# A change to a kernel

A Trainium2 kernel in raw Bass. Each change is traced through the code before it is run; then its result is given, and at the end why.

## The inputs

From the reference program:

~~~python
D_MODEL = 1024
BATCH = 1
SEQ = 512
DEPTH = 1
HEAD_DIM = 64
MIX_WIDTH = D_MODEL
NSA_HEADS = MIX_WIDTH // 2 // HEAD_DIM
NSA_KV_HEADS = 2
SWA_HEADS = MIX_WIDTH // 2 // HEAD_DIM
SWA_KV_HEADS = 2
CMP_BLOCK = 32
CMP_STRIDE = 16
CMP_HIDDEN = 256
SEL_BLOCK = 64
SEL_TOPK = 16
SEL_Q_CHUNK = 64
NSA_WINDOW = 512
SWA_WINDOW = 128
BAND_BLOCK = 128
N_NSA_BRANCHES = 3
D_FF = 2816
NORM_EPS = 1e-6
NEG_INF = -1e30
FORCE_SCORE = 1e9
ATTN_SCALE = HEAD_DIM ** -0.5
PROJ_SPLITS = (NSA_HEADS * HEAD_DIM, 2 * N_NSA_BRANCHES * NSA_KV_HEADS * HEAD_DIM, N_NSA_BRANCHES * NSA_HEADS, SWA_HEADS * HEAD_DIM, 2 * SWA_KV_HEADS * HEAD_DIM)
PROJ_WIDTH = sum(PROJ_SPLITS)
DEPTH_2 = 2
CHUNK = 64
LEFT_CHUNKS = 8
BAND_CHUNKS = LEFT_CHUNKS + 1
BAND = BAND_CHUNKS * CHUNK
MIX_WIDTH_2 = D_MODEL
RWKV_WIDTH = MIX_WIDTH_2 // 2
ATT_WIDTH = MIX_WIDTH_2 - RWKV_WIDTH
RWKV_HEADS = RWKV_WIDTH // HEAD_DIM
ATT_HEADS = ATT_WIDTH // HEAD_DIM
DECAY_LORA = 64
AAA_LORA = 64
GATE_LORA = 128
def setup_inputs(seed=0):
    out = dict(first_inputs(seed))
    for name, value in second_inputs(seed + 1).items():
        if name != "x":
            out[name + "_2"] = value
    return out
def setup_inputs(seed=0):
    import zlib
    import numpy as np
    out = dict(_drawn_inputs(seed))
    spreads = {}
    factors = {'cmp_k_pos': 3.849,
     'cmp_k_b1': 64.0,
     'cmp_v_b1': 8.0,
     'swa_sinks': 2.908,
     'l0_a0_2': 3.654,
     'l0_k_k_2': 11.519,
     'l0_lnx_b_2': 6.613,
     'l1_pw1_b_2': 7.057,
     'l1_dw_b_2': 3.859,
     'l1_ln_b_2': 7.562,
     'l1_pw2_b_2': 4.779}
    for name, (base, spread) in spreads.items():
        noise = np.random.default_rng([zlib.crc32(name.encode()), seed]).standard_normal(out[name].shape)
        drawn = base * np.exp(spread * noise) if base else spread * noise
        out[name] = jnp.asarray(drawn.astype(out[name].dtype))
    for name, factor in factors.items():
        out[name] = (out[name] * factor).astype(out[name].dtype)
    return out
~~~

## The kernel

This version passes the check below. Parts that the changes do not touch are left out, as marked.

~~~python
from contextlib import ExitStack
import numpy as np
import concourse.bass as bass
from concourse import mybir
F32 = mybir.dt.float32
F32R = mybir.dt.float32r
BF16 = mybir.dt.bfloat16
ALU = mybir.AluOpType
ACT = mybir.ActivationFunctionType
P = 128
T = 512
D = 1024
KD = D // P
TT = T // P
HD = 64
KU = 8
RING = 4
# ... lines 18 to 24 left out
    at, base = 0, {}
# ... lines 26 to 34 left out
        base[name] = at
# ... lines 36 to 57 left out
def stream_load(sp, c):
    def load(u, slot):
        sp.dma_start(c.w_raw[:, slot], c.weights[u]).then_inc(c.s_raw[slot], 16)
# ... lines 61 to 69 left out
def stream_high(act, c, u, slot, turn, width=KU):
    act.wait_ge(c.s_raw[slot], turn * 16 + 16)
# ... lines 72 to 76 left out
def stream_low(pool, c, first, end, width=KU):
    def low(u, slot):
        pool.wait_ge(c.s_hi, u + 1)
        pool.tensor_tensor(c.w_lo[:, slot, 0:width], c.w_raw[:, slot, 0:width], c.w_hi[:, slot, 0:width].bitcast(F32),
                           ALU.subtract).then_inc(c.s_lo, 1)
    turns = (end - first) // RING
    if turns > 0:
        with pool.Fori(0, turns) as i:
            for s in range(RING):
                low(i * RING + (first + s), (first + s) % RING)
    for u in range(first + turns * RING, end):
        low(u, u % RING)
def split_products(pe, c, out, slot, rhs_hi, rhs_lo, kts, k0=0, start=True, stop=True, before=None, cols=P):
    for k in kts:
        if before is not None:
            before(k)
        hi, lo = c.w_hi[:, slot, k, 0:cols], c.w_lo[:, slot, k, 0:cols]
        first, last = start and k == kts[0], stop and k == kts[-1]
        pe.matmul(out, hi, rhs_hi(k0 + k), start=first, stop=False)
        pe.matmul(out, hi, rhs_lo(k0 + k), start=False, stop=False)
        mm = pe.matmul(out, lo, rhs_hi(k0 + k), start=False, stop=last)
    return mm
def first_units(pe, c, u, rhs_hi, rhs_lo, before, between=None, count=2):
    pe.wait_ge(c.s_lo, u + count)
    pe.wait_ge(c.s_evac, u + START + count - RING)
    for k in range(KU):
        before(k)
# ... lines 104 to 159 left out
def first_low(pool, c):
    half = KU // 2
# ... lines 162 to 166 left out
    stream_low(pool, c, 1, 2)
# ... lines 168 to 171 left out
    half = KU // 2
# ... lines 173 to 201 left out
def token_values_pe(pe, c, bank, values):
    for t in range(TT):
        mm = pe.matmul(c.ps[:, bank, t * P:t * P + P], values[:, t:t + 1].broadcast_to([P, P]), c.ident[:],
# ... lines 205 to 249 left out
def renorm_dve(dve, c, k):
    dve.scalar_tensor_tensor(out=c.x[:, k], in0=c.x[:, k], scalar=c.column("final_norm", k), in1=c.rstd[:],
                             op0=ALU.mult, op1=ALU.mult).then_inc(c.s_xr, 1)
def up_pe(pe, c, base, units, xn_ready, first):
    hi, lo = (lambda k: c.xn_hi[:, k]), (lambda k: c.xn_lo[:, k])
    def turn(i, slots):
        for s in slots:
            u, slot = base + s, (base + s) % RING
            pe.wait_ge(c.s_lo, i * RING + (u + 1))
            pe.wait_ge(c.s_evac, i * RING + (u + START + 1 - RING))
            split_products(pe, c, c.ps[:, slot], slot, hi, lo, range(KD)).then_inc(c.s_pe, 1)
    if base == 0:
        input_units_pe(pe, c)
        turn(0, range(2, RING))
    elif first is not None:
        first_units(pe, c, base, hi, lo, lambda k: pe.wait_ge(c.s_xn, xn_ready + k + 1), first)
        turn(0, range(2, RING))
    with pe.Fori(0 if first is None else 1, units // RING) as i:
        turn(i, range(RING))
# ... lines 269 to 295 left out
def down_pe(pe, c, base, nk, hi, lo, ready, together=0):
    per = -(-nk // KU)
    def turn(i, slots, ready):
        for s in slots:
            u, g = base + s, s % per
            bank = (u - g) % RING
            pe.wait_ge(c.s_lo, i * RING + (u + 1))
            if g == 0:
                pe.wait_ge(c.s_evac, i * RING + (u + START + 1 - RING))
            split_products(pe, c, c.ps[:, bank], u % RING, lambda k: hi[:, k], lambda k: lo[:, k],
                           range(min(KU, nk - g * KU)), k0=g * KU, start=g == 0, stop=g == per - 1,
                           before=(lambda k: ready(g * KU + k)) if ready is not None and s < per else None,
                           ).then_inc(c.s_pe, 1)
    if together:
        first_units(pe, c, base, lambda k: hi[:, k], lambda k: lo[:, k], ready, count=together)
        turn(0, range(together, RING), None)
    with pe.Fori(1 if together else 0, KD * per // RING) as i:
        turn(i, range(RING), None if together else ready)
# ... lines 314 to 318 left out
def layer_end_act(act, c, base, nk, i, gain=None, gain_sq=None, kept=None, ahead=RING - 1):
# ... lines 320 to 351 left out
def layer_end_dve(dve, c, base, nk, i, coef, scaled_base=None, gain=None, gain_sq=None, bias=None):
# ... lines 353 to 403 left out
    def __init__(self, kind, q, k_hi, k_lo, v, side, tile, bias, biased, prepare=None, start=-3e38,
                 table_used=None, sink=None, gate=None, row_mask=None, opens=False, closes=False, pair_done=False,
                 o_before=0):
        self.kind, self.side, self.tile = kind, side, tile
        self.q, self.k_hi, self.k_lo, self.v = q, k_hi, k_lo, v
        self.bias, self.biased, self.prepare, self.start = bias, biased, prepare, start
# ... lines 410 to 441 left out
def half_rows(side):
    return slice(side * HD, side * HD + HD)
def attention_steps_pe(pe, c, a, passes):
    n_banks = passes_before(passes)
    def scores(n):
# ... lines 447 to 449 left out
        for i in range(TT):
            if n >= 1:
                pe.wait_ge(a.s_max, TT * (n - 1) + max(i, 1) + 1)
            width = p.kind.width[i] if p.kind is BLOCKS else max(p.kind.width[i], 256)
            out = score_tile(c, i, width)
            keys = slice(p.kind.first[i] * P, p.kind.first[i] * P + width)
# ... lines 456 to 458 left out
    def turn(n):
        p = passes[n]
        for bank in range(len(p.kind.banks)):
            if n >= 1:
                pe.wait_ge(a.s_low, n_banks[n - 1] + min(bank + 1, len(passes[n - 1].kind.banks)))
            for key, b, col, q0, q1 in p.kind.turned:
                if b != bank:
                    continue
                for i in range(q0, q1):
                    pe.wait_ge(a.s_scaled, TT * n + i + 1)
                    at = at_column(p.kind, i) + (key - p.kind.first[i]) * P
                    mm = pe.matmul(c.ps[0:p.kind.rows, T_BANK + bank, col + (i - q0) * P:col + (i - q0) * P + P],
                                   a.p[:, n % 3, at:at + p.kind.rows], a.diagonal[:, n % 2, i], start=True, stop=True)
            mm.then_inc(a.s_turned, 1)
    def values(n):
        p = passes[n]
        out = c.ps[:, O_BANK + p.side]
        if p.opens and p.o_before > 0:
            pe.wait_ge(a.s_osum, p.o_before)
        first = p.opens
        for x, (key, b, col, q0, q1) in enumerate(p.kind.turned):
            pe.wait_ge(a.s_low, n_banks[n] + b + 1)
            w = slice(b * 512 + col, b * 512 + col + (q1 - q0) * P)
            rows = slice(0, p.kind.rows)
            for w_part in (a.pt_hi, a.pt_lo):
                mm = pe.matmul(out[:, q0 * P:q1 * P], p.v(key), w_part[rows, n % 2, w], start=first,
                               stop=p.closes and x == len(p.kind.turned) - 1 and w_part is a.pt_lo, skip_group_check=True)
                first = False
        mm.then_inc(a.s_values, 1)
    return scores, turn, values
def attention_pe(pe, c, a, passes):
    scores, turn, values = attention_steps_pe(pe, c, a, passes)
    scores(0)
    scores(1)
    for n in range(-1, len(passes)):
        scores(n + 3)
        if n + 1 < len(passes):
            turn(n + 1)
        if n >= 0:
            values(n)
def attention_steps_act(act, c, a, passes):
    n_banks = passes_before(passes)
    def softmax(n):
# ... lines 502 to 505 left out
        for i in range(TT):
            at = slice(at_column(p.kind, i), at_column(p.kind, i) + p.kind.width[i])
# ... lines 508 to 511 left out
    def high(n):
        p = passes[n]
        for b, width in enumerate(p.kind.banks):
# ... lines 515 to 541 left out
def attention_steps_dve(dve, c, a, passes):
    n_banks = passes_before(passes)
    steps = scale_steps(passes)
    def maxima(n):
# ... lines 546 to 549 left out
        for i in range(TT):
            dve.wait_ge(a.s_scores, TT * n + max(i, 1) + 1)
            at = slice(at_column(p.kind, i), at_column(p.kind, i) + p.kind.width[i])
            dve.tensor_tensor_reduce(out=a.p[:, n % 3, at], in0=score_tile(c, i, p.kind.width[i]),
                                     in1=p.bias(i), scale=1.0, scalar=p.start, op0=ALU.add, op1=ALU.max,
                                     accum_out=a.maxima[:, n % 2, i:i + 1]).then_inc(a.s_max, 1)
        dve.wait_ge(a.s_max, TT * n + TT)
# ... lines 557 to 576 left out
    def low(n):
        p = passes[n]
        for b, width in enumerate(p.kind.banks):
            dve.wait_ge(a.s_high, n_banks[n] + b + 1)
            at = slice(b * 512, b * 512 + width)
# ... lines 582 to 607 left out
def attention_steps_pool(pool, c, a, passes):
    n_banks = passes_before(passes)
    steps = scale_steps(passes)
    def prepare(n):
        if n < len(passes) and passes[n].prepare is not None:
            passes[n].prepare(pool)
    def diagonal(n):
        pool.wait_ge(a.s_scale, steps[n + 1])
        if n >= 2:
            pool.wait_ge(a.s_turned, n_banks[n - 1])
        for i in range(0, TT, 2):
            pool.tensor_tensor(a.diagonal[:, n % 2, i:i + 2], c.ident[:].unsqueeze(1).broadcast_to([P, 2, P]),
                               a.scale[:, n % 2, i:i + 2].unsqueeze(2).broadcast_to([P, 2, P]), ALU.mult).then_inc(a.s_scaled, 2)
# ... lines 621 to 629 left out
    return prepare, diagonal, outputs
def attention_pool(pool, c, a, passes):
    prepare, diagonal, outputs = attention_steps_pool(pool, c, a, passes)
    prepare(0)
    prepare(1)
    for n in range(-1, len(passes)):
        if n + 1 < len(passes):
            diagonal(n + 1)
# ... lines 638 to 641 left out
def attention_buffers(c, sb, sem, tag, o_hi=None, o_lo=None, o32=None, pt=None):
# ... lines 643 to 645 left out
    a.diagonal = c.y[:, 0:2].rearrange("p a (t n) -> p a t n", n=P)
# ... lines 647 to 659 left out
def attention_view(a, o32, sem, tag):
    b = Parts()
    b.o_hi, b.o_lo, b.o32 = a.o_hi, a.o_lo, o32
    b.p, b.diagonal, b.pt_hi, b.pt_lo, b.moved, b.whole = a.p, a.diagonal, a.pt_hi, a.pt_lo, a.moved, a.whole
# ... lines 664 to 666 left out
def attention_semaphores(a, sem, tag):
    a.s_scores = sem(tag + "s_scores")
    a.s_max = sem(tag + "s_max")
# ... lines 670 to 691 left out
def mixer_units():
    order = list(MIX_TILES[:7])
    compression = [(q, half) for q in range(4) for half in range(2)]
    for x, name in enumerate(MIX_TILES[7:]):
# ... lines 696 to 719 left out
def stacked_high(act, ps, q, k, done):
    for side in range(2):
# ... lines 722 to 724 left out
        else:
            for rows in (slice(0, HD), slice(HD, P)):
                act.activation(k[rows, side], src, ACT.Copy).then_inc(done, 1)
def stacked_low(dve, ps, q, k_hi, k_lo, high, before, evac):
    for side in range(2):
        src = ps[side * HD:side * HD + HD]
        if q is not None:
            dve.wait_ge(high, before + side + 1)
            op = dve.tensor_tensor(q[HD:P, side], src, q[0:HD, side].bitcast(F32), ALU.subtract)
        else:
            dve.wait_ge(high, before + 2 * side + 2)
            for rows in (slice(0, HD), slice(HD, P)):
                op = dve.tensor_tensor(k_lo[rows, side], src, k_hi[0:HD, side].bitcast(F32), ALU.subtract)
    op.then_inc(evac, 1)
# ... lines 739 to 744 left out
def mixer_passes(c, a, m):
    passes = []
# ... lines 747 to 749 left out
    for x, (tile, side) in enumerate(order):
        h = tile + 4 * side
        both = dict(side=side, tile=tile, q=m.q[:, 2 * tile + side])
        gate = lambda b, h=h: m.gates[:, :, 3 * h + b]
        slot = x % 2
        def prepare(pool, h=h, slot=slot, x=x):
            if x >= 2:
                pool.wait_ge(a.s_max, TT * (3 * x - 3))
            else:
                pool.wait_ge(*((m.s_unit, 1) if x == 0 else (m.s_gates, 1)))
            pool.tensor_scalar(m.bias_cmp[:, slot], c.dist_cmp[:], -SLOPES[h] / SCALE, None, ALU.mult).then_inc(a.s_bias, 1)
            pool.tensor_scalar(m.bias[slot][:], c.dist[:], -SLOPES[h] / SCALE, None, ALU.mult).then_inc(a.s_bias, 1)
# ... lines 762 to 769 left out
    for x, (tile, side) in enumerate(order):
        h = tile + 4 * side
        slot = x % 2
        def prepare(pool, h=h, slot=slot, x=x):
            pool.wait_ge(a.s_max, TT * (21, 24)[x] if x < 2 else TT * (24 + x - 1))
            pool.tensor_scalar(m.bias[slot][:, 0:2 * P], c.dist_local[:], -SLOPES[h] / SCALE, None,
                               ALU.mult).then_inc(a.s_bias, 1)
# ... lines 777 to 782 left out
def mixer_in_pe(pe, c, m, base, xn_ready):
    first_units(pe, c, base, lambda k: c.xn_hi[:, k], lambda k: c.xn_lo[:, k],
                    lambda k: pe.wait_ge(c.s_xn, xn_ready + k + 1), lambda: norm_pe(pe, c, 1))
    for j, name in enumerate(MIX_UNITS):
# ... lines 787 to 808 left out
        mm = pe.transpose(c.ps[:, 3, t * 24:t * 24 + 24], m.sig[0:24, t * P:t * P + P], c.ident[0:24, 0:24])
# ... lines 810 to 824 left out
def mixer_in_act(act, c, m, base):
    for j, name in enumerate(MIX_UNITS):
# ... lines 827 to 839 left out
        if name in MIX_SPLIT:
            x = MIX_SPLIT.index(name)
            stacked_high(act, c.ps[:, u % RING], m.q[:, 2 * x:2 * x + 2] if x < 8 else None,
                         m.k_hi[:, 2 * x - 16:2 * x - 14] if x >= 8 else None, m.s_mhi)
# ... lines 844 to 856 left out
def mixer_in_dve(dve, c, m, base):
# ... lines 858 to 863 left out
    for j, name in enumerate(MIX_UNITS):
# ... lines 865 to 870 left out
        unit = c.ps[:, u % RING]
        if name in ("vs", "vw", "vb"):
            dve.tensor_tensor(c.y[:, MIX_TILES.index(name) - 13], unit, c.rs[:], ALU.mult).then_inc(m.s_unit, 1)
        elif name == "gate":
            dve.tensor_tensor(unit[0:24], unit[0:24], c.rs[0:24], ALU.mult).then_inc(m.s_unit, 1)
        else:
            dve.tensor_tensor(unit, unit, c.rs[:], ALU.mult).then_inc(m.s_unit, 1)
        dve.wait_ge(m.s_unit, MIX_TILES.index(name) + 1)
        if name in ("kc", "vc"):
            pos = COL["cmp_k_pos" if j == 0 else "cmp_v_pos"]
            for g in range(2):
                for odd in range(2):
                    rows = slice(odd * HD, odd * HD + HD)
# ... lines 884 to 892 left out
        elif name in MIX_SPLIT:
            x = MIX_SPLIT.index(name)
            before = 2 * x if x < 8 else 16 + 4 * (x - 8)
            if x < 8:
                stacked_low(dve, c.ps[:, u % RING], m.q[:, 2 * x:2 * x + 2], None, None, m.s_mhi, before, c.s_evac)
            else:
                k = slice(2 * x - 16, 2 * x - 14)
                stacked_low(dve, c.ps[:, u % RING], None, m.k_hi[:, k], m.k_lo[:, k], m.s_mhi, before, c.s_evac)
# ... lines 901 to 915 left out
    stacked_low(dve, c.ps[:, 4, 0:32], None, m.kc_hi, m.kc_lo, m.s_kchi, 0, m.s_vlo)
# ... lines 917 to 922 left out
def mixer_tensors(c, sb, sem):
# ... lines 924 to 948 left out
    m.s_mhi = sem("m" + "s_mhi")
    return m
MAX_REL = 128
def att_tensors(c, sb, sem):
# ... lines 953 to 959 left out
    m.s_mhi = sem("t" + "s_mhi")
# ... lines 961 to 967 left out
    passes = []
# ... lines 969 to 972 left out
        def prepare(pool, slot=slot, n=4 * half + x):
            pool.wait_ge(m.s_table[slot], 16 * (half + 1))
            pool.tensor_scalar(m.bias[:, slot], m.bias[:, slot], 1.0 / SCALE, None, ALU.mult).then_inc(m.s_biased, 1)
            pool.wait_ge(m.s_biased, 2 * n + 1)
            pool.memset(m.bias[0:HD, slot, T - HD:T], -1e31).then_inc(m.s_biased, 1)
# ... lines 978 to 986 left out
ATT_UNITS = ("k01", "k23", "v0", "q01", "q23", "v1")
def att_base(half):
    return BASE["rwkv_in"] + len(ATT_UNITS) * half
def att_bank(half, j):
    if j >= 4:
        return (4, 7)[j - 4]
    return (att_base(0) + j) % RING if half == 0 else j
def att_pe(pe, c, a, m, half, passes, previous, following):
    scores, turn, values = attention_steps_pe(pe, c, a, passes)
    base = att_base(half)
    def unit(j, first=0, end=KD):
        if first == 0:
            pe.wait_ge(c.s_lo, base + j + 1)
        mm = split_products(pe, c, c.ps[:, att_bank(half, j)], (base + j) % RING, lambda k: c.xn_hi[:, k],
                            lambda k: c.xn_lo[:, k], range(first, end), start=first == 0, stop=end == KD)
        if end == KD:
            mm.then_inc(c.s_pe, 1)
    def turn_values(v, rows, bank, evacuated):
        pe.wait_ge(c.s_evac, evacuated + START)
        for t in range(TT):
            mm = pe.transpose(c.ps[:, bank, t * P:t * P + P], rows[:, t * P:t * P + P], c.ident[:])
        mm.then_inc(m.s_vt, 1)
    if half == 0:
        first_units(pe, c, base, lambda k: c.xn_hi[:, k], lambda k: c.xn_lo[:, k],
                    lambda k: pe.wait_ge(c.s_xn, 3 * KD + k + 1), lambda: norm_both_pe(pe, c, 3))
        for j in (2, 3):
            pe.wait_ge(c.s_evac, base + j + START + 1 - RING)
            unit(j)
# ... lines 1015 to 1032 stand in the diff
    pe.wait_ge(m.s_vlo, 2 * half + 1)
    values(0)
# ... lines 1035 to 1045 stand in the diff
        if first == 0:
            pe.wait_ge(c.s_lo, u + 1)
            pe.wait_ge(c.s_evac, u + START - 1)
        mm = split_products(pe, c, c.ps[:, bank], u % RING, lambda k: c.xn_hi[:, k], lambda k: c.xn_lo[:, k],
                            range(first, end), start=first == 0, stop=end == KD)
        if end == KD:
            mm.then_inc(c.s_pe, 1)
    return part
def att_table_load(act, c, m, n):
    if n < NH:
        act.dma_start(m.bias[:, n % 4], c.table[n]).then_inc(m.s_table[n % 4], 16)
def att_act(act, c, a, m, half, passes):
    softmax, high, outputs = attention_steps_act(act, c, a, passes)
    base = att_base(half)
    def weights(u):
        stream_high(act, c, u, u % RING, u // RING)
    def values(v, bank):
        act.wait_ge(m.s_vt, 2 * half + v + 1)
        act.activation(high_part(m.v[:, v]), by_head(c.ps[:, bank]), ACT.Copy).then_inc(m.s_vhi, 1)
    if half == 0:
        act.wait_ge(c.s_pe, base + START)
        act.wait_ge(c.s_ss, KD * 4)
        for n in range(4):
            att_table_load(act, c, m, n)
        weights(base + 3)
# ... lines 1071 to 1077 stand in the diff
        x = slice(0, 2) if name in ("k01", "q01") else slice(2, 4)
# ... lines 1079 to 1084 stand in the diff
    softmax(2)
    weights(base + 5 + RING)
    values(1, 7)
    high(1)
    outputs(0)
    softmax(3)
    high(2)
    outputs(1)
    high(3)
    outputs(2)
# ... lines 1095 to 1105 stand in the diff
    before = {"k01": 0, "k23": 4, "q01": 8, "q23": 10}
    def scaled(j, out):
        dve.wait_ge(c.s_pe, base + j + START + 1)
        dve.tensor_tensor(out, c.ps[:, att_bank(half, j)], c.rs[:], ALU.mult).then_inc(m.s_unit, 1)
        dve.wait_ge(m.s_unit, len(ATT_UNITS) * half + j + 1)
    def values(v, bank):
# ... lines 1112 to 1138 stand in the diff
    scaled(5, c.root[:])
    dve.nop().then_inc(c.s_evac, 1)
    maxima(3)
    values(1, 7)
    scale(2)
    low(1)
    outputs(0)
    scale(3)
    low(2)
    outputs(1)
# ... lines 1149 to 1154 left out
LEVELS = (2, 4, 8, 16, 32)
EXP_HALF = float(np.exp(-0.5))
GN_EPS = 64e-5
def rwkv_preparation():
    pe = ["lora_w", "kknorm", "lora_a", "kkb", "bonus"]
    act = ["k1", "k2", "r1", "r2", "sq", "v1", "v2", "root", "sigw", "siga", "ld", "rks", "eP", "ePi", "ePp", "ePn", "ePe"]
    dve = ["raw1", "raw0", "raw2", "rootmax", "rec", "recx", "L", "kk", "bon"]
    pool = ["k", "kk0", "r", "v", "ka", "kfin", "rk", "lp", "le", "A", "b0", "B", "K", "Bp", "Kp", "pend", "R"]
    return pe, act, dve, pool
def rwkv_steps():
    levels = range(len(LEVELS))
    last = len(LEVELS) - 1
    pe = ["prod", "lab", "turnA", "turnB", "turnK", "turnV"]
    for lv in levels:
        pe += [f"w{lv}"] + ([f"d{lv}"] if lv < last else []) + [f"e{lv}"] + (["lv"] if lv == 0 else [])
# ... lines 1170 to 1173 left out
    for lv in levels:
        dve += [f"W{lv}"] + (["gd"] if lv == 0 else []) + ([f"D{lv}"] if lv < last else []) + [f"E{lv}"]
# ... lines 1176 to 1182 left out
def rwkv_tensors(c, sb, sem):
# ... lines 1184 to 1187 left out
    w.r, w.k, w.v = (sb("rk" + x, [P, T]) for x in "rkv")
# ... lines 1189 to 1201 left out
    w.S = c.dist[:].rearrange("p (c n) -> p c n", n=HD)
    w.y32 = sb("y32", [P, PAIRS, T])
# ... lines 1204 to 1211 left out
    w.tmp, w.tmp2, w.rk = c.y[:, 0], c.y[:, 1], c.y[:, 2]
# ... lines 1213 to 1240 left out
def step_counter(sem, steps):
    pos = {name: i for i, name in enumerate(steps)}
# ... lines 1243 to 1259 left out
def rwkv_units_pe(pe, c, base, n):
    for j in range(n):
        u = base + j
        pe.wait_ge(c.s_lo, u + 1)
        pe.wait_ge(c.s_evac, u + START + 1 - RING)
        split_products(pe, c, c.ps[:, u % RING], u % RING, lambda k: c.xn_hi[:, k], lambda k: c.xn_lo[:, k],
                       range(KD)).then_inc(c.s_pe, 1)
TURN_BANKS = (6, 7, 5, 4)
HALF = (slice(0, HD), slice(HD, P))
def tiles():
# ... lines 1270 to 1275 stand in the diff
        return 4, 5, 6
    if t == PAIRS - 2:
        return ((u + 3) % RING,) * 3
    return (u + 2) % RING, (u + 2) % RING, (u + 1) % RING
def parities(ap):
    return ap.rearrange("p (b x n) -> p x b n", x=2, n=CH)
def parity_banks(ps, bank):
    return ps[:, bank:bank + 2, 0:TT * CH].rearrange("p x (b n) -> p x b n", n=CH)
def spread(norm):
    return norm[:, 1].rearrange("p b s -> p (b s)").unsqueeze(2).broadcast_to([P, 2 * TT, HD])
def rwkv_pe(pe, c, w, base):
    pre, ways, end = preparation_waits(w), rwkv_waits(w), tail_waits(w)
    prepared, done, ended = pre["pe"][0], ways["pe"][0], end["pe"][0]
    PA = lambda j, name: pre["act"][1](pe, j, name)
    PV = lambda j, name: pre["dve"][1](pe, j, name)
    PL = lambda j, name: pre["pool"][1](pe, j, name)
    A = lambda j, name: ways["act"][1](pe, j, name)
    V = lambda j, name: ways["dve"][1](pe, j, name)
    TA = lambda t, name: end["act"][1](pe, t, name)
    TV = lambda t, name: end["dve"][1](pe, t, name)
    ps = c.ps
    first_unit = lambda j: base + 2 + 3 * j
    def unit_part(j, first, end):
        for step in range(first, end):
            x, k = step // KU, step % KU
            u = first_unit(j) + x
# ... lines 1302 to 1307 stand in the diff
                    PV(j - 1, "bon")
            mm = split_products(pe, c, ps[:, u % RING], u % RING, lambda k: c.xn_hi[:, k], lambda k: c.xn_lo[:, k],
                                range(k, k + 1), start=k == 0, stop=k == KU - 1)
            if k == KU - 1:
                mm.then_inc(c.s_pe, 1)
    out_hi = lambda k: w.y_hi[k] if k < PAIRS else w.o_hi[k - PAIRS]
    out_lo = lambda k: w.y_lo[k] if k < PAIRS else w.o_lo[k - PAIRS]
    def out_part(first, end):
        for step in range(first, end):
            k, x = (step // 3 + PAIRS) % KD, step % 3
            u = first_unit(PAIRS) + x
            if k == PAIRS:
# ... lines 1320 to 1323 left out
                if x == 2:
                    PV(PAIRS - 1, "bon")
# ... lines 1326 to 1333 left out
    def fourth_part(first, end):
        u = first_unit(PAIRS) + 3
        if first == 0:
# ... lines 1337 to 1339 left out
            PV(PAIRS - 1, "kk")
# ... lines 1341 to 1351 left out
    def prepare(j, part):
        if j >= PAIRS:
            return
        u, cols = first_unit(j), slice(j * P, j * P + P)
        b_w, b_norm, b_turned = preparation_banks(u, j)
        if part == "lora_w":
            if j >= 1:
                pe.wait_ge(c.s_evac, u + START + 3)
            mm = pe.matmul(ps[:, b_w], w.lora_w[0:HD, 0, cols], w.lora_in[0:HD, 0], start=True, stop=True)
        elif part == "kknorm":
            PA(j, "sq")
            for b in range(TT):
                mm = pe.matmul(ps[:, b_norm, 2 * b:2 * b + 2], w.tmp2[:, b * P:b * P + P], c.ones_head[:, 0:P:HD],
                               start=True, stop=True)
        elif part == "lora_a":
            if j >= 2:
                TV(j - 2, "yc")
            mm = pe.matmul(ps[:, b_turned], w.lora_w[HD:P, 0, cols], w.lora_in[HD:P, 0], start=True, stop=True)
        elif part == "kkb":
            PA(j, "siga")
            PV(j, "recx")
            for b in range(TT):
                mm = pe.transpose(ps[:, b_turned, b * P:b * P + P], w.tmp2[:, b * P:b * P + P], c.ident[:])
        else:
            PL(j, "rk")
# ... lines 1377 to 1383 stand in the diff
            return
        bank, b_gate, norms = tail_banks(base, t)
        if name == "mean":
            if t < PAIRS - 2:
                pe.wait_ge(c.s_evac, first_unit(t + 2) + START + 3)
            if t == PAIRS - 2:
                PV(PAIRS - 1, "kk")
            mm = pe.matmul(ps[:, bank], c.ones_head[:], w.YL[:], start=True, stop=True)
        elif name == "var":
            if t < PAIRS - 2:
                PA(t + 2, "root")
            TA(t, "ysq")
            for b in range(TT):
                mm = pe.matmul(ps[:, norms, 8 + 2 * b:10 + 2 * b], w.ysq[:, b], c.ones_head[:, 0:P:HD], start=True, stop=True)
        elif name == "yrb":
            if t < PAIRS - 2:
                PV(t + 2, "kk")
            TV(t, "yrecx")
            for b in range(TT):
                mm = pe.transpose(ps[:, bank, b * P:b * P + P], w.ysq[:, b], c.ident[:])
        else:
            cols = slice(t * P, t * P + P)
# ... lines 1406 to 1420 left out
    prepare(0, "kkb")
    unit_part(1, KU + 4, 3 * KU)
    prepare(0, "bonus")
    at = lambda b, s: slice(b * P + s * HD, b * P + s * HD + HD)
    group = lambda b, s: slice((s * TT + b) * CH, (s * TT + b) * CH + CH)
    block = lambda b: slice(b * CH, b * CH + CH)
    token = lambda b, p: slice((2 * b + p) * CH, (2 * b + p) * CH + CH)
    for j in range(PAIRS):
        AR = w.AR
        q, t = j + 1, j - 1
# ... lines 1431 to 1437 stand in the diff
        for part in range(2):
            for b, s, p in tiles():
                x = b % 2 * 2 * P + part * P
                mm = pe.matmul(ps[HALF[p], 4 + 2 * s + b // 2, x:x + P], w.BK[HALF[s], 2 * b + p, part],
                               AR[HALF[s], :, token(b, p)], start=True, stop=True)
        done("prod", mm)
        tail(t, "mean")
        fill(j, 0, 2)
        V(j, "mm0")
        for b, s, p in tiles():
# ... lines 1448 to 1452 left out
        for x, name in enumerate(("turnA", "turnB", "turnK", "turnV")):
            V(j, ("mm1", "mm1", "dm", "dm")[x])
            if j == 0 and name in ("turnB", "turnK"):
                PL(j, ("Bp", "Kp")[x - 1])
# ... lines 1457 to 1461 left out
        for lv in range(len(LEVELS)):
            V(j, "E" if lv == 0 else f"D{lv - 1}")
            if lv == 0:
                A(j, "tV")
# ... lines 1466 to 1492 left out
        A(j, "lv")
# ... lines 1494 to 1497 left out
        A(j, "u")
# ... lines 1499 to 1501 left out
        A(j, "z")
# ... lines 1503 to 1522 left out
        A(j, "h")
# ... lines 1524 to 1552 left out
def rwkv_act(act, c, w, base):
    pre, ways, end = preparation_waits(w), rwkv_waits(w), tail_waits(w)
    prepared, done, ended = pre["act"][0], ways["act"][0], end["act"][0]
    PE_ = lambda j, name: pre["pe"][1](act, j, name)
    PA = lambda j, name: pre["act"][1](act, j, name)
    PV = lambda j, name: pre["dve"][1](act, j, name)
    PL = lambda j, name: pre["pool"][1](act, j, name)
# ... lines 1560 to 1563 left out
    ps = c.ps
    def high(u):
        stream_high(act, c, u + RING - 1, (u + RING - 1) % RING, (u + RING - 1) // RING)
    def prepare(j, part):
        if j >= PAIRS:
            return
        b_w, b_norm, b_turned = preparation_banks(base + 2 + 3 * j, j)
        def shifted(x, name, dst):
            PV(j, f"raw{x}")
            at = 4 * x + j
            prepared(name + "1", act.activation(dst[:], w.raw[:, x, 1:], ACT.Copy, scale=w.ommu[:, at:at + 1]))
            PA(j, name + "1")
            prepared(name + "2", act.activation(w.raw[:, x, 0:T], w.raw[:, x, 0:T], ACT.Copy,
                                                scale=c.column("l0_shift_mu_2", at)))
        if part == "shift":
            if j >= 1:
                PL(j - 1, "R")
            shifted(1, "k", w.k)
            shifted(0, "r", w.r)
            if j == 0:
                high(base + 3)
            PL(j, "kk0")
            prepared("sq", act.activation(w.tmp2, w.kk[:], ACT.Square))
        elif part == "value":
            shifted(2, "v", w.v)
        elif part == "root":
            PE_(j, "kknorm")
            prepared("root", act.activation(w.norm[:, 0], ps[:, b_norm, 0:2 * TT].rearrange("p (b s) -> p b s", s=2),
                                            ACT.Sqrt))
        elif part == "gates":
            PE_(j, "lora_w")
            prepared("sigw", act.activation(w.ld[:], ps[:, b_w], ACT.Sigmoid, bias=c.column("l0_w0_2", j)))
            PE_(j, "lora_a")
            prepared("siga", act.activation(w.a[:], ps[:, b_turned], ACT.Sigmoid, bias=c.column("l0_a0_2", j)))
            PA(j, "sigw")
            prepared("ld", act.activation(w.ld[:], w.ld[:], ACT.Copy, scale=-EXP_HALF))
            PL(j, "r")
            prepared("rks", act.activation(w.rk, w.r[:], ACT.Copy, scale=c.column("l0_r_k_2", j)))
        else:
            PV(j, "L")
            prepared("eP", act.activation(w.eP[:], w.L[:], ACT.Exp))
            PL(j, "r")
            prepared("ePi", act.activation(w.ePi, w.L[:], ACT.Exp, scale=-1.0))
            PL(j, "lp")
            prepared("ePp", act.activation(w.ePp, w.ePp, ACT.Exp))
            PA(j, "ePp")
            prepared("ePn", act.activation(w.ePp, w.ePp, ACT.Copy, scale=-1.0))
            PL(j, "le")
            prepared("ePe", act.activation(w.ePe, w.ePe, ACT.Exp))
# ... lines 1613 to 1642 left out
    for j in range(PAIRS):
        prepare(j + 1, "shift")
        for x, name in enumerate(("A", "B", "K", "V")):
            E(j, "turn" + name)
# ... lines 1647 to 1649 left out
        if j == PAIRS - 1:
            PL(j, "R")
# ... lines 1652 to 1662 left out
        if j == PAIRS - 1:
            for x in range(2):
                TV(x, "out")
                act.activation(w.y_hi[x], w.y32[:, x], ACT.Copy).then_inc(w.s_whi, 1)
# ... lines 1667 to 1677 left out
    act.activation(w.y_hi[PAIRS - 2], w.y32[:, PAIRS - 2], ACT.Copy).then_inc(w.s_whi, 1)
# ... lines 1679 to 1681 left out
    act.activation(w.y_hi[PAIRS - 1], w.y32[:, PAIRS - 1], ACT.Copy).then_inc(w.s_whi, 1)
def rwkv_pool(pool, c, w, base):
    pre, ways = preparation_waits(w), rwkv_waits(w)
    prepared = pre["pool"][0]
    PA = lambda j, name: pre["act"][1](pool, j, name)
    PV = lambda j, name: pre["dve"][1](pool, j, name)
# ... lines 1688 to 1694 left out
    stream_low(pool, c, base + 5, base + 6)
    pool.wait_ge(w.s_wlora, 3)
    for j in range(PAIRS):
        if j >= 1:
            mine(j - 1, "R")
# ... lines 1700 to 1710 left out
        prepared("rk", pool.tensor_tensor(w.rk, w.rk, w.k[:], ALU.mult))
        PV(j, "L")
# ... lines 1713 to 1716 left out
        if j >= 1:
            stream_low(pool, c, base + 6 + 3 * j, base + 9 + 3 * j)
        PV(j, "kk")
        PA(j, "ePe")
        prepared("A", pool.tensor_tensor(w.AR[:, 0], w.kk[:], w.ePp, ALU.mult))
# ... lines 1722 to 1724 left out
        prepared("K", pool.tensor_tensor(w.BK[:, :, 1], chunks(w.k[:]), chunks(w.ePi), ALU.mult))
        prepared("Bp", pool.tensor_tensor(w.BKp[:, 0], w.tmp, w.ePe, ALU.mult))
        prepared("Kp", pool.tensor_tensor(w.BKp[:, 1], w.k[:], w.ePe, ALU.mult))
        prepared("pend", pool.tensor_copy(w.pend[:, j % 2], w.eP[:, CH - 1:T:CH]))
        if j >= 1:
            V(j - 1, "ru")
            prepared("R", pool.tensor_tensor(w.AR[:, 1], w.r[:], w.eP[:], ALU.mult))
        else:
            mine(j, "pend")
            prepared("R", pool.nop())
        if j == 0:
            pool.wait_ge(c.s_lo, base + 8)
            stream_low(pool, c, base + 8, base + 9)
    mine(PAIRS - 1, "R")
# ... lines 1739 to 1743 left out
    for x in range(PAIRS - 1):
        pool.wait_ge(w.s_whi, x + 1)
        pool.tensor_tensor(w.y_lo[x], w.y32[:, x], w.y_hi[x].bitcast(F32), ALU.subtract).then_inc(w.s_wlow, 1)
def rwkv_dve(dve, c, w, base):
    pre, ways, end = preparation_waits(w), rwkv_waits(w), tail_waits(w)
    prepared, done, ended = pre["dve"][0], ways["dve"][0], end["dve"][0]
    PE_ = lambda j, name: pre["pe"][1](dve, j, name)
    PA = lambda j, name: pre["act"][1](dve, j, name)
    PL = lambda j, name: pre["pool"][1](dve, j, name)
# ... lines 1753 to 1755 left out
    A = lambda j, name: ways["act"][1](dve, j, name)
    TE = lambda t, name: end["pe"][1](dve, t, name)
    TA = lambda t, name: end["act"][1](dve, t, name)
    ours = lambda t, name: end["dve"][1](dve, t, name)
    ps = c.ps
    blocks = lambda ap: ap.rearrange("p (b n) -> p b n", n=P)
    groups = lambda ap: ap.rearrange("p s b n -> p (s b) n")
    banked = lambda bank: ps[:, bank].rearrange("p (g n) -> p g n", n=CH)
    over = lambda mask: mask.unsqueeze(1).broadcast_to([P, 2 * TT, CH])
    D, Et, Wt = groups(w.D[:]), groups(w.E[:]), groups(w.W[:])
    def prepare(j, part):
        if j >= PAIRS:
# ... lines 1768 to 1776 stand in the diff
            mine(j, "raw2")
            dve.nop().then_inc(c.s_evac, 3)
        elif part == "rec":
            PA(j, "root")
            prepared("rootmax", dve.tensor_scalar(w.norm[:, 0], w.norm[:, 0], 1e-12, None, ALU.max))
            mine(j, "rootmax")
            prepared("rec", dve.reciprocal(w.norm[:, 1], w.norm[:, 0]))
            mine(j, "rec")
            prepared("recx", dve.tensor_copy(w.tmp2.rearrange("p (x n) -> p x n", n=HD), spread(w.norm)))
        elif part == "L":
            PA(j, "ld")
            prepared("L", dve.tensor_tensor_scan(w.L[:], w.scan_keep.rearrange("p c n -> p (c n)"), w.ld[:], 0.0,
                                                 ALU.mult, ALU.add))
        elif part == "kk":
            PE_(j, "kkb")
# ... lines 1792 to 1798 stand in the diff
        bank, b_gate, _ = tail_banks(base, t)
        if name == "yc":
            TE(t, "mean")
            own(t, "y")
            ended("yc", dve.scalar_tensor_tensor(out=w.yc, in0=blocks(ps[:, bank]), scalar=-1.0 / HD, in1=blocks(w.YL[:]),
                                                 op0=ALU.mult, op1=ALU.add))
        elif name == "yrec":
            TA(t, "yroot")
            ended("yrec", dve.reciprocal(w.ynorm[:, 1], w.ynorm[:, 0]))
            ours(t, "yrec")
            ended("yrecx", dve.tensor_copy(w.ysq.rearrange("p b (s n) -> p (b s) n", s=2), spread(w.ynorm)))
        elif name == "yn":
            TE(t, "yrb")
            ended("yn", dve.scalar_tensor_tensor(out=w.yc, in0=w.yc, scalar=c.column("l0_lnx_w_2", t),
                                                 in1=blocks(ps[:, bank]), op0=ALU.mult, op1=ALU.mult))
            ours(t, "yn")
            mine(t, "bon")
            ended("ysum", dve.scalar_tensor_tensor(out=blocks(w.y32[:, t]), in0=w.yc, scalar=c.column("l0_lnx_b_2", t),
                                                   in1=blocks(w.y32[:, t]), op0=ALU.add, op1=ALU.add))
        else:
            dve.wait_ge(w.s_wlast, 1) if t == PAIRS - 1 else TE(t, "gate")
            ours(t, "ysum")
            ended("out", dve.tensor_tensor(w.y32[:, t], w.y32[:, t], ps[:, b_gate], ALU.mult))
# ... lines 1822 to 1853 left out
    PL(0, "r")
    PA(0, "eP")
    dve.tensor_tensor(w.AR[:, 1], w.r[:], w.eP[:], ALU.mult).then_inc(w.s_rfirst, 1)
    prepare(0, "bon")
    for j in range(PAIRS):
# ... lines 1859 to 1876 left out
        for lv in range(len(LEVELS)):
            E(j, f"w{lv}")
            done(f"W{lv}", dve.tensor_tensor(Wt, banked(6), over(c.level[:, lv + 1, 0:CH]), ALU.mult))
            if lv == 0:
                PL(j, "pend")
# ... lines 1882 to 1903 left out
        A(j, "h")
        done("S1", dve.tensor_copy(w.S[:, 1], w.H[:, 0]))
        for ch in range(2, NCH):
# ... lines 1907 to 1910 left out
            elif ch == 6:
                prepare(q, "bon")
        E(j, "y")
        A(j, "yl")
# ... lines 1915 to 1919 left out
    dve.tensor_tensor(w.y_lo[t], w.y32[:, t], w.y_hi[t].bitcast(F32), ALU.subtract).then_inc(w.s_wlast, 1)
CONSTANT_PARTS = 11
def rwkv_constants(pool, c, part):
    def select(ap, pattern, base, mult, op=ALU.is_ge, fill=0.0):
# ... lines 1924 to 1927 left out
    if part == 0:
        for ap, value in ((c.level, 1.0), (c.mask4, 1.0), (c.ones_head, 1.0), (c.ident_head, 0.0), (c.gn_eps, GN_EPS),
# ... lines 1930 to 1949 left out
    elif part == 9:
        ap = c.ones_head[:].rearrange("p (h n) -> p h n", n=HD)
# ... lines 1952 to 2052 left out
def conv_pe(pe, c, v, base, xn_ready):
    def sums(values, squares, start, stop):
        for x, src in enumerate((values, squares)):
# ... lines 2056 to 2062 left out
    for j, (kind, n) in enumerate(CONV_UNITS):
# ... lines 2064 to 2076 left out
        else:
            bank = value_bank(base, n) if kind == "value" else gate_bank(base, n)
# ... lines 2079 to 2082 left out
            split_products(pe, c, c.ps[:, bank], u % RING, lambda k: c.xn_hi[:, k], lambda k: c.xn_lo[:, k],
# ... lines 2084 to 2091 left out
        mm = sums(None, c.sq[:, n % 2], False, n == KD - 1)
# ... lines 2093 to 2096 left out
def conv_act(act, c, v, base):
# ... lines 2098 to 2112 left out
    for j, (kind, n) in enumerate(CONV_UNITS):
# ... lines 2114 to 2142 left out
def conv_pool(pool, c, v, base):
# ... lines 2144 to 2166 left out
    for j, (kind, n) in enumerate(CONV_UNITS):
        stream_low(pool, c, base + j + RING - 1, base + j + RING, conv_width(j + RING - 1))
# ... lines 2169 to 2289 left out
def output_pe(pe, c, i, base):
    def turn(h, t):
        for k in range(4):
            if t == 0:
                pe.wait_ge(c.s_x, KD * i + 4 * h + k + 1)
            mm = pe.transpose(c.ps[:, output_bank(base, h, t), k * P:k * P + P], c.x[:, 4 * h + k, t * P:t * P + P],
                              c.ident[:])
        mm.then_inc(c.s_tout, 1)
    for t in range(TT):
        turn(0, t)
    pe.wait_ge(c.s_ss, KD * (i + 1))
    for t in range(TT):
        mm = pe.matmul(c.ps[:, SUM_BANK, t:t + 1], c.ss[:, t * P:t * P + P], c.ones[:, 0:1], start=True, stop=True)
    mm.then_inc(c.s_msum, 1)
    for t in range(TT):
# ... lines 2305 to 2310 left out
        turn(1, t)
# ... lines 2312 to 2328 left out
def program(nc, x, weights, params, lora, table, dw, out):
    ctx = ExitStack()
    with ctx:
# ... lines 2332 to 2336 left out
        c.weights, c.lora, c.table, c.dw = weights, lora, table, dw
        c.out = out.rearrange("a (t p) d -> (a t) p d", p=P)
        c.ps = ctx.enter_context(nc.psum_tensor("ps", [P, 8, 512], F32))
# ... lines 2340 to 2356 left out
        c.ones_head = sb("ones_head", [P, P])
# ... lines 2358 to 2413 left out
        c.s_evac = sem("s_evac")
# ... lines 2415 to 2457 left out
        passes = mixer_passes(c, a, m)
        @block.gpsimd
        def _(pool):
# ... lines 2461 to 2464 left out
            stream_low(pool, c, 2, split)
            attention_pool(pool, c, a, passes)
            conv, own = B["pw1"], B["rwkv_in"] + 12
            for part in range(CONSTANT_PARTS):
                stream_low(pool, c, split + part * RING, split + part * RING + RING)
                rwkv_constants(pool, c, part)
            stream_low(pool, c, split + CONSTANT_PARTS * RING, att_base(0) + 7)
            att_pool(pool, c, ta, att_passes(c, ta, t, 0), att_base(0) + 7, att_base(0) + 9)
            stream_low(pool, c, att_base(0) + 9, att_base(1) + 7)
            att_pool(pool, c, tb, att_passes(c, tb, t, 1), att_base(1) + 7, att_base(1) + 9)
            stream_low(pool, c, att_base(1) + 9, own + 5)
            rwkv_pool(pool, c, w, own)
            stream_low(pool, c, own + 18, conv + RING - 1)
            conv_pool(pool, c, v, conv)
            stream_low(pool, c, conv + len(CONV_UNITS) + RING - 1, UNITS)
        last = 7
        def gain(name):
            return lambda n: c.column(name, n)
        both = lambda n: c.gains[:, n:n + 1]
        @block.scalar
        def _(act):
            input_act(act, c)
            def ffn(name, f, i, following, gain_sq=None):
# ... lines 2488 to 2491 left out
                layer_end_act(act, c, B[name + "_downB"], F1 - F1A, i + 1, following, gain_sq)
            def mlp(name, i, following, kept=None):
# ... lines 2494 to 2496 left out
                layer_end_act(act, c, B[name + "_downB"], F1A, i + 1, following, kept=kept)
# ... lines 2498 to 2512 left out
            output_act(act, c, last, B["mlp1_downB"])
        @block.tensor
        def _(pe):
# ... lines 2516 to 2533 left out
            for half, x in ((0, ta), (1, tb)):
                u = att_base(half + 1)
                following = next_unit_pe(pe, c, u, 0 if half == 0 else u % RING)
                att_pe(pe, c, x, t, half, att_passes(c, x, t, half), (None, ta)[half], following)
# ... lines 2538 to 2543 left out
            output_pe(pe, c, last, B["mlp1_downB"])
        @block.vector
        def _(dve):
            def ffn(name, f, i, scaled, following, gain_sq=None):
                norm_dve(dve, c, i)
                glu_up_dve(dve, c, B[name + "_upA"], F1A, f, f, B[name + "_upA"])
                down_dve(dve, c, B[name + "_downA"], F1A, 0.5, scaled)
                glu_up_dve(dve, c, B[name + "_upB"], F1 - F1A, f + F1A, f + F1A, B[name + "_upB"])
                layer_end_dve(dve, c, B[name + "_downB"], F1 - F1A, i + 1, 0.5, scaled + KD, following, gain_sq)
            def mlp(name, f, i, scaled, following):
                norm_squared_dve(dve, c, i)
                mlp_up_dve(dve, c, B[name + "_upA"], F1A, f, f)
                down_dve(dve, c, B[name + "_downA"], F1A, 1.0, scaled)
                mlp_up_dve(dve, c, B[name + "_upB"], F1A, f + F1A, f + F1A)
                layer_end_dve(dve, c, B[name + "_downB"], F1A, i + 1, 1.0, scaled + KD, following)
# ... lines 2559 to 2578 left out
            output_dve(dve, c, last, B["mlp1_downB"])
def diagonal(values):
    m = np.zeros((P, P), np.float32)
    m[np.arange(P), np.arange(P)] = values
    return m
def weight_units(a):
# ... lines 2585 to 2610 left out
    for unit in MIX_UNITS:
        if unit in tiles:
            put(tiles[unit])
        else:
            q, half = unit
# ... lines 2616 to 2623 left out
    for half in range(2):
        at_unit = {"q": 14, "k": 18, "v": 22}
        for name in ATT_UNITS:
            tile(at_unit[name[0]] + 2 * half + (name in ("q23", "k23", "v1")))
# ... lines 2628 to 2633 left out
    for j, (kind, n) in enumerate(CONV_UNITS):
        if kind == "taps":
            first = KU * tap_part(j)
            put(np.concatenate([diagonal(a["l1_dw_2"][t, n * P:n * P + P]) for t in range(first, min(first + KU, TAP_COUNT[n]))], 0))
# ... lines 2638 to 2653 left out
def kernel(**inputs):
# ... lines 2655 to 2657 left out
    arrays = {"x": a["x"], "weights": weight_units(a), "params": np.ascontiguousarray(parameter_columns(a)),
# ... lines 2659 to 2667 left out
~~~

## The check

Each version is built for the chip and then run in the instruction-level simulator with its race detector on. The run must end, and the outputs must be finite and agree with the reference within bounds. A version can fail by a data race, a semaphore race, a deadlock, NaN or inf, wrong values, a read of memory that it has not written, or a refusal by the build. The simulator fills memory that was never written with NaN and refuses most reads of bytes that still belong to an earlier tile.

## Change 1, to the kernel above

~~~diff
--- before.py
+++ after.py
@@ -1015,18 +1015,18 @@
     else:
         for j in (1, 2, 3):
             unit(j)
-    unit(4)
     if previous is not None:
         pe.wait_ge(previous.s_osum, 4)
+    unit(4)
     turn_values(0, c.ss, 6, base + 3)
     pe.wait_ge(c.s_evac, base + 4 + START)
     scores(0)
     scores(1)
-    unit(5, 0, 4)
+    unit(5, 0, 5)
+    turn(0)
     pe.wait_ge(c.s_evac, base + 5 + START)
     scores(2)
-    turn(0)
-    unit(5, 4, KD)
+    unit(5, 5, KD)
     scores(3)
     turn_values(1, c.root, 7, base + 6)
     turn(1)
@@ -1035,11 +1035,12 @@
     turn(2)
     pe.wait_ge(m.s_vlo, 2 * half + 2)
     values(1)
+    pe.wait_ge(a.s_max, TT * len(passes))
+    following(0, 2)
     turn(3)
-    pe.wait_ge(a.s_max, TT * len(passes))
-    following(0, 4)
+    following(2, 5)
     values(2)
-    following(4, KD)
+    following(5, KD)
     values(3)
 def next_unit_pe(pe, c, u, bank):
     def part(first, end):
@@ -1071,7 +1072,8 @@
         norm_both_act_root(act, c, 3)
         act.activation(c.root_t[:, 0:1], c.eps[:], ACT.Exp)
     for j, name in enumerate(ATT_UNITS[:5]):
-        weights(base + j + RING)
+        if name != "q23":
+            weights(base + j + RING)
         if name == "v0":
             continue
         act.wait_ge(m.s_unit, len(ATT_UNITS) * half + j + 1)
@@ -1079,6 +1081,7 @@
         stacked_high(act, c.ps[:, att_bank(half, j)], m.q[:, x] if name[0] == "q" else None,
                      m.k_hi[:, x] if name[0] == "k" else None, m.s_mhi)
     values(0, 6)
+    weights(base + 4 + RING)
     softmax(0)
     softmax(1)
     high(0)
@@ -1095,11 +1098,15 @@
     outputs(3)
 def att_pool(pool, c, a, passes, low_first, low_end):
     prepare, diagonal, _ = attention_steps_pool(pool, c, a, passes)
-    for n in range(len(passes)):
+    for n in range(3):
         prepare(n)
-    stream_low(pool, c, low_first, low_end)
-    for n in range(len(passes)):
-        diagonal(n)
+    stream_low(pool, c, low_first, low_first + 1)
+    diagonal(0)
+    prepare(3)
+    diagonal(1)
+    stream_low(pool, c, low_first + 1, low_end)
+    diagonal(2)
+    diagonal(3)
 def att_dve(dve, c, a, m, half, passes):
     maxima, scale, low, outputs = attention_steps_dve(dve, c, a, passes)
     base = att_base(half)
@@ -1112,27 +1119,33 @@
         dve.wait_ge(m.s_vhi, 2 * half + v + 1)
         dve.tensor_tensor(low_part(m.v[:, v]), by_head(c.ps[:, bank]), high_part(m.v[:, v]).bitcast(F32),
                           ALU.subtract).then_inc(m.s_vlo, 1)
+    def rescaled(k):
+        renorm_dve(dve, c, k)
+        renorm_dve(dve, c, k + 1)
     if half == 0:
         norm_both_dve(dve, c, 3)
-    for j, name in enumerate(ATT_UNITS[:5]):
+    for j, name in enumerate(ATT_UNITS[:4]):
         if name == "v0":
             scaled(j, c.ss[:])
             dve.nop().then_inc(c.s_evac, 1)
+            if half == 1:
+                rescaled(2 * j)
             continue
         bank = c.ps[:, att_bank(half, j)]
         scaled(j, bank)
-        x = slice(0, 2) if name in ("k01", "q01") else slice(2, 4)
-        if name[0] == "q":
+        x = slice(2, 4) if name == "k23" else slice(0, 2)
+        if name == "q01":
             stacked_low(dve, bank, m.q[:, x], None, None, m.s_mhi, 12 * half + before[name], c.s_evac)
         else:
             stacked_low(dve, bank, None, m.k_hi[:, x], m.k_lo[:, x], m.s_mhi, 12 * half + before[name], c.s_evac)
-        if half == 0 and j < 2:
-            for k in range(j * KD // 2, j * KD // 2 + KD // 2):
-                renorm_dve(dve, c, k)
-    values(0, 6)
+        if half == 1:
+            rescaled(2 * j)
+    scaled(4, c.ps[:, att_bank(half, 4)])
     maxima(0)
     maxima(1)
     scale(0)
+    stacked_low(dve, c.ps[:, att_bank(half, 4)], m.q[:, 2:4], None, None, m.s_mhi, 12 * half + before["q23"], c.s_evac)
+    values(0, 6)
     maxima(2)
     scale(1)
     low(0)
@@ -1270,6 +1283,8 @@
     return [(b, s, p) for b in range(TT) for s in range(2) for p in range(2)]
 def preparation_banks(u, j):
     return (4, 5, 6) if j == 0 else (u % RING, (u + 1) % RING, (u + 2) % RING)
+def bonus_bank(u, j):
+    return (u + 2) % RING if j == 0 else (u + 1) % RING
 def tail_banks(base, t):
     u = base + 2 + 3 * (t + 2)
     if t == PAIRS - 1:
@@ -1302,6 +1317,8 @@
             if k == 0:
                 pe.wait_ge(c.s_lo, u + 1)
                 pe.wait_ge(c.s_evac, u + START + 1 - RING)
+                if j == 2 and x == 0:
+                    PV(0, "bon")
                 if j >= 2 and x == 1:
                     PA(j - 1, "sigw")
                 if j >= 2 and x == 2:
@@ -1377,7 +1394,7 @@
             PA(j, "root")
             if j >= 2:
                 TA(j - 2, "yroot")
-            mm = pe.matmul(ps[:, b_norm], c.ones_head[:], w.rk, start=True, stop=True)
+            mm = pe.matmul(ps[:, bonus_bank(u, j)], c.ones_head[:], w.rk, start=True, stop=True)
         prepared(part, mm)
     def tail(t, name):
         if t < 0:
@@ -1431,7 +1448,6 @@
         if j == 0:
             PL(j, "K")
             pe.wait_ge(w.s_rfirst, 1)
-            PV(j, "bon")
         else:
             PL(j, "R")
             V(t, "y")
@@ -1768,9 +1784,9 @@
             return
         b_w, b_norm, b_turned = preparation_banks(base + 2 + 3 * j, j)
         if part == "raw":
-            if j >= 1:
-                PL(j - 1, "R")
-            for x in (1, 0, 2):
+            for x, last in ((1, "A"), (0, "K"), (2, "Kp")):
+                if j >= 1:
+                    PL(j - 1, last)
                 unit = base + 2 + 3 * j + x
                 dve.wait_ge(c.s_pe, base + 2 + 3 * j + max(x, 1) + START + 1)
                 prepared(f"raw{x}", dve.tensor_tensor(w.raw[:, x, 1:], ps[:, unit % RING], c.rs[:], ALU.mult))
@@ -1792,7 +1808,8 @@
             prepared("kk", dve.tensor_tensor(w.kk[:], w.kk[:], ps[:, b_turned], ALU.mult))
         else:
             PE_(j, "bonus")
-            prepared("bon", dve.tensor_tensor(w.y32[:, j], w.v[:], ps[:, b_norm], ALU.mult))
+            bank = bonus_bank(base + 2 + 3 * j, j)
+            prepared("bon", dve.tensor_tensor(w.y32[:, j], w.v[:], ps[:, bank], ALU.mult))
     def tail(t, name):
         if t < 0:
             return
~~~

### Trace

1. Hunks in order.
(a) `att_pe`: the `previous.s_osum` wait goes before `unit(4)`. `unit(5)` is cut at 5 instead of 4. `turn(0)` moves ahead of `pe.wait_ge(c.s_evac, base + 5 + START)` and `scores(2)`.
(b) `following` is cut at 2 and 5, with part of it before `turn(3)`.
(c) `att_act`: `weights(base + 4 + RING)` moves after `values(0, 6)`.
(d) `att_pool`: prepares, weight lows and diagonals are interleaved.
(e) `att_dve`: `renorm_dve` moves to half 1. The low part of q23 moves after `scale(0)`, and `values(0, 6)` moves after that.
(f) `rwkv_pe` and `rwkv_dve`: the j = 0 bonus gets a new bank, `PV(j, "bon")` moves, and the raw waits become finer.

2. Which banks does the attention use? `att_bank` gives 4 for j = 4 (q23) and 7 for j = 5. `turn_values` uses 6 and 7. `values` writes `O_BANK + p.side`, and its first two calls wait on `m.s_vlo` for the transposes in banks 6 and 7, so O_BANK fits 6.
The line defining `T_BANK` is left out, so its range is inferred from sizes. T = 512 and the band is 9 chunks of 64 = 576 tokens, so causal attention has 1+2+3+4 = 10 key/query blocks of 128 columns. That is 1280 fp32 columns, or three banks of 512. Scores need the same: tiles 0 and 1 share a bank (hence `max(i, 1) + 1`), and tiles 2 and 3 take one each.
`scores(0)` was issued in the passing code after only `base + 4 + START`, with q23 in bank 4 possibly not evacuated, so bank 4 is not a score bank. Three score banks and banks 6, 7 leave three banks for the turned probabilities, bank 4 among them. Bank 4 is thus a turned bank.

3. Does `turn(0)` still come after the last read of q23 in bank 4? Before the change, PE waited for `c.s_evac >= base + 5 + START` before `turn(0)`. The fifth increment (after k01, k23, v0, q01) is q23's, from `stacked_low`'s `op.then_inc(evac, 1)`. That wait closed the access.
After the change PE issues `unit(4)`, `turn_values(0, c.ss, 6)`, the wait for `base + 4 + START`, `scores(0)`, `scores(1)`, `unit(5, 0, 5)`, `turn(0)`, and only then the wait for `base + 5 + START`.

4. What else could order it? Inside `turn(0)` the `a.s_low` wait stands under `if n >= 1`, so it is skipped at n = 0. What remains is `pe.wait_ge(a.s_scaled, TT * n + i + 1)`, values 1 to 4.
`a.s_scaled` is raised by the Pool `diagonal(0)`, after `pool.wait_ge(a.s_scale, steps[1])`, which the scale work of pass 0 meets. On DVE the order is now `scaled(4, ...)`, `maxima(0)`, `maxima(1)`, `scale(0)`, `stacked_low(... bank 4 ...)`, `values(0, 6)`. The increments of `scale(0)` precede the q23 reads, so they cannot signal that those reads ended.

5. Could Pool bring in a later DVE event? Before `diagonal(0)` it runs `prepare(0..2)`, which waits on `m.s_table` and its own `m.s_biased`, and `stream_low(low_first, low_first + 1)` for unit base + 7. The latter waits on `c.s_hi >= base + 8`, raised by ACT `weights(base + 3 + RING)` at j = 3, before ACT handles q23. None of these carries q23's `s_evac`.
`unit(5, 0, 5)` waits only on `c.s_lo >= base + 6`. The ACT high read of q23 precedes `softmax(0)` in its queue, but the DVE low read is a separate access that waits on that high part and is issued after `scale(0)`.

6. Run with half 0. DVE finishes `scale(0)` and starts two subtractions, `src = ps[side * HD:side * HD + HD]` over 512 columns of bank 4. At the same moment Pool is free to build the diagonals and raise `s_scaled` to 2, then 4. PE then writes the turned banks, `c.ps[0:rows, T_BANK + bank, ...]`, one of which is bank 4 by step 2.
DVE reads and PE writes partitions 0 to 127 of one bank with nothing between them. The Trainium skill's PSUM page says a PE write and a DVE read in the same bank and quadrant at once raise PSUM_COLLISION. If PE wins, q23's low part is also computed from overwritten data. The same occurs in half 1.

7. Remaining places: the rest of attention. Without the moved turn, could DVE block? `values(0, 6)` needs `m.s_vhi`, which ACT raises before `softmax(0)`. `maxima(0)` needs `scores(0)`, which needs only four evacuations, so no cycle appears.
`rescaled(2 * j)` for j = 0..3 covers k = 0..7 once, the v0 branch included. The waiters on `c.s_xr` are left out.
`prepare(3)` comes after `diagonal(0)` and before `maxima(3)` needs it. `following(0, 2)` reads unit base + 6, whose low part was made before `att_pool`.

8. RWKV. The bonus for j = 0 writes bank (u + 2) % 4, which held the v unit. It waits for `PL(j, "rk")`, and in the Pool step order "v" precedes "rk"; "v" should follow from raw2, though those Pool lines are left out. The next unit in that bank is u + 6, meaning j = 2 and x = 0, where the new `PV(0, "bon")` stands. Banks for j = 1 are u + 3 to u + 5 modulo 4, which miss it. This closes as far as printed.
The finer raw waits, "A", "K" and "Kp", guard whatever `w.raw` shares; the declaration is left out, so nothing is concluded.

9. Weighing. The unordered pair in bank 4, PE `turn(0)` against DVE `stacked_low` of q23, follows from the printed queues and the inferred bank range. It exists on every schedule as missing order, whichever side is faster. No deadlock or build refusal was found ahead of it. The forecast is a data race in PSUM during the first attention half. The remaining doubt is the unprinted value of `T_BANK`.

Verdict before the run: it fails with a data race (chance of passing: 10 in 100).

### Result

The version failed with a data race.

~~~text
PsumBankConflict: PSUM bank conflict (core 0): PE WRITE(ps) and the earlier DVE READ(ps) both use PSUM bank 4, partitions 0-31, and nothing orders them: the earlier instruction is DVE instruction #887 and engine PE is only synchronized with DVE instructions through #886.
Prior Instruction I-14248 : DVE TensorTensor wait:S[ts_mhi]>=11 out=[dt.float32r@sb_aq_set+132096:[[2048, 64], [1, 512]]] in=[dt.float32@ps_set+2048:[[4096, 64], [1, 512]], dt.float32@sb_aq_set+1024:[[2048, 64], [1, 512]]] op=AluOpType.subtract 
Current Instruction I-7142 :  PE Matmult wait:S[t0_s_scaled]>=3 out=[dt.float32@ps_set+2048:[[4096, 128], [1, 128]]] in=[dt.float32@sb_y_set+256:[[1536, 128], [1, 128]], dt.float32@sb_t0_p_set+640:[[3840, 128], [1, 128]]] start_tensor_calc=True stop_tensor_calc=True tile_size=(128, 128) tile_position=(0, 0) 
~~~

## Trying a fix

Steps 3 to 6 already found this fault. The PE write to bank 4 waits only for `t0_s_scaled` 3; DVE #887, waiting for `ts_mhi` 11, is q23's first low subtraction, while PE knows DVE through #886. A repair must put q23's evacuation wait before `turn(0)`.

~~~diff
--- before.py
+++ after.py
@@ -1024,6 +1024,6 @@
     scores(1)
     unit(5, 0, 5)
+    pe.wait_ge(c.s_evac, base + 5 + START)
     turn(0)
-    pe.wait_ge(c.s_evac, base + 5 + START)
     scores(2)
     unit(5, 5, KD)
~~~

The fifth evacuation increment follows both low subtractions of q23, so every write of `turn(0)` now comes after them, in both halves. DVE reaches that increment with only `scores(0)` and `scores(1)`, both issued before the wait, and ACT raises `s_mhi` before `softmax(0)`, so no cycle arises. `turn(0)` still precedes `scores(2)`. The remaining risk is a fault hidden until now: the left-out waiters on `c.s_xr`, or the RWKV bank and raw-buffer changes. Chance of passing: 82 in 100.

The patched version passed the check.

The run confirms that the `s_evac` wait closes the race and that no deadlock or second simulator fault follows; the patched version was not run on a chip. The patch cures the fault. It gives up the overlap of `turn(0)` with q23's low subtractions, and keeps `turn(0)` ahead of `scores(2)`. No other printed place needs mending. The sentence that a repair must put the wait before `turn(0)` is too strict: by the printed order, `stacked_low` for q23 put back ahead of `scale(0)` would also order the reads first, through `s_scale` and `s_scaled`. That repair was not run. The RWKV hunks passed only together with the rest, so none of them is proven alone.

## Why change 1 failed

The Trainium skill's PSUM page gives the deciding rule, and the message applies it: two engines on one bank and quadrant need an order. Before the change two things protected these lines: PE's `s_evac` wait preceded `turn(0)`, and DVE's `stacked_low` for q23 preceded `scale(0)`. Change 1 took away both, so no wait that PE meets before the writes of `turn(0)` counts an increment that follows those reads.

A chip could give wrong results: where the accesses overlap, the page reports `PSUM_COLLISION` and wrong data for colliding reads, and the writes could replace q23 before its low part is taken. Chip not run.

The trace in hindsight. The forecast was right, and by the real cause. Steps 3 to 6 decided it.

Step 2 inferred the turned banks from sizes, because the line for `T_BANK` is left out. The message settles that `turn(0)` writes bank 4. It does not settle which of the turned banks this is. The reported write is the one with diagonal offset 256 = 2 x 128, so i = 2. That half 1 races too, as step 6 says, follows from the shared code, but the failing run stopped in half 0.

Step 8 rested partly on left-out Pool lines and the unprinted `w.raw` declaration. The patched version's pass shows no simulator fault there.

To carry over. When a PSUM access is moved ahead of a semaphore wait, or another engine's earlier accesses to the same bank and quadrant are moved later, list the waits that remain before it. Check that at least one of them counts, directly or through other engines, an increment on the last of those accesses or on a later compute instruction of its engine, or one that stands behind a wait or an explicit drain covering that access.
